# Two-layer diffusion transformer block with Winograd feed-forward and mixed-attention branches

A Trainium2 kernel in Tile, and a series of changes to it. Each change is traced through the code, then its result is given.

The kernel runs two layers over 512 stream tokens and 256 context tokens: a gated feed-forward, a mixer and a second feed-forward, each with adaptive modulation and a layer norm. The token rows sit in six `self.res` tiles, and `turn` transposes them into `self.act` as a high and a low F32R part, from which `mm3` builds each product with three matmuls into PSUM. For `f` from 2 up, `ffn` uses a Winograd scheme on half blocks A11 to A22 and their sums S1 to S4, prepared by the generator `sums`; its output is multiplied by `w_out`, in `branch_out` or, for the last part, in `ffn` itself, and goes through `add` into `self.res`. The modulation matrices are computed by `ada_batch` steps, all but the first two batches interleaved by `ffn` under the key `f`, with the gate rows passing through the DRAM tile `self.mrow`. The generator or callable in `self.behind` scales the residual before the next `add`; the order between engines comes from the tile dependencies that are tracked in program order.

## The inputs

The reference program's inputs, by name, type and shape:

~~~text
x: float32 [1, 512, 1024]
c: float32 [1, 1024]
ctx: float32 [1, 256, 1024]
c_ctx: float32 [1024]
ada_w: float32 [2, 1024, 9216]
ada_b: float32 [2, 9216]
ln_g: float32 [2, 3, 1024]
ln_b: float32 [2, 3, 1024]
ffn1_w_in: float32 [2, 1024, 5632]
ffn1_w_out: float32 [2, 2816, 1024]
mix_w_in: float32 [2, 1024, 2824]
mix_w_out: float32 [2, 1024, 1024]
mix_norm_g: float32 [2, 1024]
swa_sink: float32 [2, 4]
ssd_conv_w: float32 [2, 5, 1, 768]
ssd_conv_b: float32 [2, 768]
ssd_dt_bias: float32 [2, 2, 4]
ssd_A_log: float32 [2, 2, 4]
ssd_D: float32 [2, 4]
gqa_q_norm: float32 [2, 64]
gqa_k_norm: float32 [2, 64]
na_rpb: float32 [2, 4, 15, 31]
ffn2_w_in: float32 [2, 1024, 5632]
ffn2_w_out: float32 [2, 2816, 1024]
~~~

## The kernel

This version passes the check below. Parts that the changes do not touch are left out, as marked.

~~~python
from contextlib import ExitStack
from functools import partial
from itertools import chain, repeat
import numpy as np
import concourse.bass as bass
import concourse.tile as tile
from concourse import mybir
from concourse._compat import with_exitstack
F32 = mybir.dt.float32
F32R = mybir.dt.float32r
I32 = mybir.dt.int32
AF = mybir.ActivationFunctionType
ALU = mybir.AluOpType
AX = mybir.AxisListType
PSUM = bass.MemoryType.PSUM
P = 128
D = 1024
KD = D // P
NX = 512
NCTX = 256
NT = NX + NCTX
XT = (0, 1, 2, 3)
CT = (4, 5)
DEPTH = 2
DFF = 2816
NF = DFF // P
EPS = 1e-5
ALPHA = (2 * DEPTH) ** 0.25
NEG = -1e30
C_A, C_Z, C_XBC, C_C, C_D, C_BDT = 0, 512, 768, 1536, 2048, 2816
K_COS, K_SIN, K_SWA = 0, 256, 768
K_U, K_L, K_GT, K_LT = 1664, 1792, 1920, 2048
K_DT = 2176
K_N = 2184
BY_SUM = (0, 4, 1, 5, 2, 6, 3, 7)
K_ID, K_SEL = K_N, K_N + P
GATES = (2, 5, 8)
N_SLOTS = 2 * len(GATES)
K_ALL = K_SEL + 4 * N_SLOTS
M_IN, M_0, M_3 = 0, 384, 640
M_N = 896
def _constants():
# ... lines 43 to 68 left out
    qc = np.tile(np.arange(16), 8)[:, None]
    for off, b, chunks in ((M_IN, 1, (0, 1, 2)), (M_0, 0, (0, 1)), (M_3, 3, (2, 3))):
        for n, ch in enumerate(chunks):
            kc = 16 * ch + np.tile(np.arange(16), 8)[None]
# ... lines 73 to 75 left out
    return c, m
def bcast(ap, n):
    s = list(ap.shape)
    return ap.unsqueeze(len(s)).to_broadcast(s + [n])
def bcast1(ap, n):
    s = list(ap.shape)
    return ap.unsqueeze(1).to_broadcast([s[0], n] + s[1:])
# ... lines 83 to 102 left out
class Block:
    def __init__(self, ctx, tc, t, out):
# ... lines 105 to 107 left out
        pool = lambda name, **kw: ctx.enter_context(tc.tile_pool(name=name, **kw))
# ... lines 109 to 115 left out
    def name(self, s):
        self.n += 1
        return f"{s}_{self.n}"
    def sb(self, pool, shape, tag, dt=F32, **kw):
        return pool.tile([P] + list(shape), dt, tag=tag, name=self.name(tag), **kw)
    def ps1(self):
        return self.p1.tile([P, 512], F32, tag="ps1", name=self.name("ps1"))
    def psp(self):
        return self.pp.tile([P, 512], F32, tag="psp", name=self.name("psp"))
    def ps2(self):
        return self.p2.tile([P, 2, 512], F32, tag="ps2", name=self.name("ps2"))
    def pool(self, name, **kw):
        kw.setdefault("bufs", 1)
        return self.tc.tile_pool(name=self.name(name), reuse_waits="tile", **kw)
# ... lines 130 to 145 left out
    def conditioning(self):
        nc, t, keep = self.nc, self.t, self.keep
        self.ident, self.sel = self.sb(keep, [P], "ident"), self.sb(keep, [4 * N_SLOTS], "sel")
        nc.sync.dma_start(self.ident, t["consts"][:, K_ID:K_ID + P])
        nc.sync.dma_start(self.sel, t["consts"][:, K_SEL:K_ALL])
        ada_b = t["ada_b"].rearrange("l (n c) -> l n c", c=P)
        ps = self.turned([t["c"].rearrange("o (k c) -> (o k) c", c=P), t["c_ctx"].rearrange("(k c) -> k c", c=P),
                          ada_b[0]], None)
        n = 2 * (N_SLOTS - 1)
        self.cs = self.sb(keep, [KD, 32 + n], "cs")
        nc.vector.memset(self.cs, 0.0)
        nc.scalar.activation(self.cs[:, :, n:n + 2], ps[:, :16].rearrange("p (s k) -> p k s", s=2), AF.Silu)
        self.ada_bT = [self.sb(keep, [72], "adabT0")]
        nc.vector.tensor_copy(self.ada_bT[0], ps[:, 16:88])
        self.mT = self.sb(keep, [DEPTH, 9, KD, 2], "mT")
        self.mrow = self.tc.dram_tile([DEPTH, 3, 2, D], F32, name="mrow")
    def constants(self):
        nc, t, keep = self.nc, self.t, self.keep
        self.ada_bT.append(self.turned([t["ada_b"].rearrange("l (n c) -> l n c", c=P)[1]], "adabT1"))
        self.ones = self.sb(keep, [P], "ones")
        nc.vector.memset(self.ones, 1.0)
        self.zero = self.sb(keep, [1], "zero")
        nc.vector.memset(self.zero, 0.0)
        ln = self.turned([t["ln_g"].rearrange("l i (k c) -> (l i k) c", c=P),
                          t["ln_b"].rearrange("l i (k c) -> (l i k) c", c=P)], "lnT")
        self.ln_gT = ln[:, 0:48].rearrange("p (l i k) -> p l i k", l=2, i=3)
        self.ln_bT = ln[:, 48:96].rearrange("p (l i k) -> p l i k", l=2, i=3)
        sm = self.turned([t["mix_norm_g"].rearrange("l (k c) -> (l k) c", c=P),
                          t["ssd_conv_w"].rearrange("l w o (k c) -> (l w o k) c", c=P),
                          t["ssd_conv_b"].rearrange("l (k c) -> (l k) c", c=P)], "smT")
        self.normT = sm[:, 0:16].rearrange("p (l k) -> p l k", l=2)
        self.convwT = sm[:, 16:76].rearrange("p (l w k) -> p l w k", l=2, w=5)
        self.convbT = sm[:, 76:88].rearrange("p (l k) -> p l k", l=2)
        def spread(name, pat, n, tag):
            v = self.sb(keep, [n], tag)
            nc.sync.dma_start(v, t[name].rearrange(pat).unsqueeze(0).to_broadcast([P, n]))
            return v
        self.dtb = spread("ssd_dt_bias", "l d h -> (l d h)", 16, "dtb").rearrange("p (l e) -> p l e", l=2)
        self.A = spread("ssd_A_log", "l d h -> (l d h)", 16, "Aneg")
        nc.scalar.activation(self.A, self.A, AF.Exp)
        nc.vector.tensor_scalar_mul(self.A, self.A, -1.0)
        self.A = self.A.rearrange("p (l e) -> p l e", l=2)
        dd = spread("ssd_D", "l h -> (l h)", 8, "ssdd").rearrange("p (l k a) -> p l k a", l=2, k=2)
        self.Dp = self.sb(keep, [2, 2], "Dp")
        for a_ in range(2):
            nc.vector.tensor_copy(self.Dp[64 * a_:64 * a_ + 64], dd[64 * a_:64 * a_ + 64, :, :, a_])
        self.sink = spread("swa_sink", "l h -> (l h)", 8, "sink").rearrange("p (l h) -> p l h", l=2)
        self.nsink = self.sb(keep, [2, 4], "nsink")
        nc.vector.tensor_scalar_mul(self.nsink, self.sink, -1.0)
    def ada_batch(self, l, ns, pool, at_once=()):
        nc, t = self.nc, self.t
        gates = ns[0] // 2 in GATES
        slots = [2 * GATES.index(n // 2) + n % 2 for n in ns] if gates else range(len(ns))
        state = {}
        def chunk(i, hf):
            if i == 0 and hf == 0:
                state["ps"] = self.ps1()
            ps = state["ps"]
            c0 = 2 * (N_SLOTS - 1 - slots[i])
            at = 4 * hf
            for j in range(len(at_once[i][hf]) if at_once else 2):
                w = at_once[i][hf][j] if at_once else self.sb(pool, [2, 512], "araw")
                kk, at = at, at + w.shape[1]
                nc.sync.dma_start(w, t["ada_w"][l, kk * P:at * P, ns[i] * 512:(ns[i] + 1) * 512]
                                  .rearrange("(k p) c -> p k c", p=P))
                for k in range(kk, at):
                    g = k % 4
                    nc.tensor.matmul(ps[32 * g:32 * g + 32, :], lhsT=self.cs[:, k, c0:c0 + 32], rhs=w[:, k - kk, :],
                                     start=i == 0 and k < 4, stop=i == len(ns) - 1 and k >= 4)
            if hf and i == len(ns) - 1:
                place(ps)
        def place(ps):
            rows = self.sb(pool, [512], "arow", bufs=1)
            nc.scalar.copy(rows, ps)
            p2 = self.ps1()
            if gates:
                for n, s in zip(ns, slots):
                    nc.sync.dma_start(rows[16 + s:17 + s, :], t["ada_b"][l:l + 1, n * 512:(n + 1) * 512])
                m = 2 * N_SLOTS
                nc.tensor.matmul(p2[:m, :], lhsT=self.sel[:, m:], rhs=rows, start=True, stop=True)
                nc.vector.tensor_copy(rows[:m], p2[:m, :])
                for n, s in zip(ns, slots):
                    nc.sync.dma_start(self.mrow[l, n // 6, :, n % 2 * 512:(n % 2 + 1) * 512], rows[2 * s:2 * s + 2])
                return
            m = 2 * len(ns)
            for j in range(4):
                nc.tensor.matmul(p2[:, m * j:m * j + m], lhsT=rows[:, j * P:(j + 1) * P], rhs=self.sel[:, :m],
                                 start=True, stop=True)
            src = p2[:, :4 * m].rearrange("p (j n s) -> p n j s", j=4, s=2)
            for i, n in enumerate(ns):
                k0 = 4 * (n % 2)
                nc.vector.tensor_tensor(self.mT[:, l, n // 2, k0:k0 + 4, :], src[:, i],
                                        bcast(self.ada_bT[l][:, 4 * n:4 * n + 4], 2), op=ALU.add)
        return [partial(chunk, i, hf) for i in range(len(ns)) for hf in range(2)]
    def mod_affine(self, l, i, halves=((0, KD),), into=None):
        nc = self.nc
        nl, m = (l + 1, 0) if i == 2 else (l, 3 * (i + 1))
        gs, bs = into or (self.sb(self.keep, [2, KD], tag, bufs=2) for tag in ("affg", "affb"))
        for lo, hi in halves:
            g, b = gs[:, :, lo:hi], bs[:, :, lo:hi]
            sh, sc = (self.mT[:, nl, m + j, lo:hi].rearrange("p k s -> p s k") for j in (0, 1))
            nc.vector.tensor_scalar(g, sc, 1.0, None, op0=ALU.add)
            if i < 0:
                nc.vector.tensor_copy(b, sh)
            else:
                nc.vector.tensor_tensor(b, g, bcast1(self.ln_bT[:, l, i, lo:hi], 2), op=ALU.mult)
                nc.vector.tensor_tensor(b, b, sh, op=ALU.add)
                nc.vector.tensor_tensor(g, g, bcast1(self.ln_gT[:, l, i, lo:hi], 2), op=ALU.mult)
        return gs, bs
    def weights(self, src, shape):
        a, b = shape
        raw = self.sb(self.wp, [1024], "wraw", bufs=2)[:, :a * b].rearrange("p (a b) -> p a b", a=a)
        self.nc.sync.dma_start(raw, src)
        n = min(a, 512 // b)
        return [w for i in range(0, a, n) for w in self.split_slot(raw[:, i:i + n])]
    def split_slot(self, raw, slot=None):
        _, a, b = raw.shape
        h, lo = (z[:, :a * b].rearrange("p (a b) -> p a b", a=a) for z in slot or (
            self.sb(self.wp, [512], x, F32R, bufs=6) for x in ("wh", "wl")))
        self.nc.scalar.copy(h, raw)
        self.nc.vector.tensor_tensor(lo, raw, h.bitcast(F32), op=ALU.subtract)
        return [(h[:, i], lo[:, i]) for i in range(a)]
    def mm3(self, out, a, b, start, stop):
        mm = self.nc.tensor.matmul
        mm(out, lhsT=a[0], rhs=b[0], start=start, stop=False)
        mm(out, lhsT=a[0], rhs=b[1], start=False, stop=False)
        return mm(out, lhsT=a[1], rhs=b[0], start=False, stop=stop)
    def xk(self, k, lo, hi):
        return self.act[0][:, k, lo:hi], self.act[1][:, k, lo:hi]
    def open_res(self):
        self.res_cm = self.pool("res")
        p = self.res_cm.__enter__()
        self.res = [self.sb(p, [D], f"res{i}") for i in range(6)]
    def close_res(self):
        self.res_cm.__exit__(None, None, None)
    def load_streams(self, tiles):
        t = self.t
        for i in tiles:
            src = t["x"][0, i * P:(i + 1) * P] if i < 4 else t["ctx"][0, (i - 4) * P:(i - 3) * P]
            self.nc.sync.dma_start(self.res[i], src)
    def scale_input(self, pool, tiles):
        for r in self.res:
            self.nc.vector.tensor_scalar(r, r, ALPHA, None, op0=ALU.mult)
            yield
    def spill_res(self, n):
        self.away = self.tc.dram_tile([n, P, D], F32, name=self.name("away"))
        for i in range(n):
            self.nc.sync.dma_start(self.away[i], self.res[i])
    def fetch_res(self, n):
        for i in range(n):
            self.nc.sync.dma_start(self.res[i], self.away[i])
    def new_sums(self, pool, tiles):
        self.half = n = len(tiles) * P // 2
        self.y = [self.sb(pool, [2 * n], f"S{k}") for k in range(KD)]
    def turn(self, tiles, aff, ks=range(KD)):
        nc = self.nc
        s = 0 if tiles[0] < 4 else 1
        n = len(tiles) * P
        lo = tiles[0] * P
        g, b = aff
        for k in ks:
            ps = self.ps1()
            for i, t in enumerate(tiles):
                nc.tensor.transpose(ps[:, i * P:(i + 1) * P], self.res[t][:, k * P:(k + 1) * P], self.ident)
            y = self.y[k][:, lo:lo + n]
            nc.scalar.activation(y, ps[:, :n], AF.Identity, scale=g[:, s, k:k + 1], bias=b[:, s, k:k + 1])
            h, l = self.xk(k, lo, lo + n)
            (nc.scalar.copy if k % 2 else nc.vector.tensor_copy)(h, y)
            nc.vector.tensor_tensor(l, y, h.bitcast(F32), op=ALU.subtract)
    def rsqrt(self, tmp, x, n, mul=1.0):
        nc = self.nc
# ... lines 317 to 324 left out
        return r
    def stats(self, t, dh, tmp, gain=None):
        nc = self.nc
        z = self.res[t]
# ... lines 329 to 334 left out
        if gain or t % 2 == 0:
            self.mv = self.sb(tmp, [2, 2], "bnmv", bufs=2)
        mv = self.mv[:, 0 if gain else t % 2]
        nc.vector.bn_aggr(mv, st.rearrange("p a b -> p (a b)"))
        if gain and t == 3:
            nc.vector.scalar_tensor_tensor(z, z, mv[:, 0:1], gain[0], op0=ALU.subtract, op1=ALU.mult)
            r = self.rsqrt(tmp, mv[:, 1:2], 1)
            for lo, hi in ((0, 512), (512, D)):
                y = z[:, lo:hi]
                nc.vector.scalar_tensor_tensor(y, y, r, gain[1][:, lo:hi], op0=ALU.mult, op1=ALU.add)
                nc.sync.dma_start(self.out[0, t * P:(t + 1) * P, lo:hi], y)
            return
        if not gain and t % 2 == 0:
            return
        tiles = (t,) if gain else (t - 1, t)
        n = len(tiles)
        r = self.rsqrt(tmp, self.mv[:, :n, 1], n)
        m = self.sb(tmp, [2], "bnm", bufs=2)[:, :n]
        nc.vector.scalar_tensor_tensor(m, self.mv[:, :n, 0], -1.0, r, op0=ALU.mult, op1=ALU.mult)
        for i, u in enumerate(tiles):
            for lo, hi in ((0, 512), (512, D)) if gain else ((0, D),):
                y = self.res[u][:, lo:hi]
                nc.scalar.activation(y, y, AF.Identity, scale=r[:, i:i + 1], bias=m[:, i:i + 1])
                if gain:
                    engine = nc.vector if t == 2 and lo else nc.gpsimd
                    for x, op in zip(gain, (ALU.mult, ALU.add)):
                        engine.tensor_tensor(y, y, x[:, lo:hi], op=op)
                    nc.sync.dma_start(self.out[0, t * P:(t + 1) * P, lo:hi], y)
    def gain(self, l, i, tmp, tags):
        gb = [self.sb(tmp, [D], tag) for tag in tags]
        for x, name in zip(gb, ("ln_g", "ln_b")):
            self.nc.sync.dma_start(x, self.t[name][l, i].unsqueeze(0).to_broadcast([P, D]))
        return gb
    def rescale(self, l, i, tmp, tiles=XT + CT, tags=("mrow0", "mrow1")):
        nc = self.nc
        gb = self.gain(l, i, self.side or tmp, tags)
        for x in gb:
            nc.scalar.mul(x, x, ALPHA)
        for lo, hi in ((0, 512), (512, D)):
            for t in tiles:
                for x, op in zip(gb, (ALU.mult, ALU.add)):
                    r = self.res[t][:, lo:hi]
                    nc.vector.tensor_tensor(r, r, x[:, lo:hi], op=op)
            yield
    def add(self, t, dh, acc, mrow, tmp, norm, gain=None):
        nc = self.nc
        y = self.sb(tmp, [512], "tmp", bufs=2)
        nc.vector.tensor_tensor(y, acc, mrow[0 if t < 4 else 1][:, dh * 512:(dh + 1) * 512], op=ALU.mult)
        r = self.res[t][:, dh * 512:(dh + 1) * 512]
        nc.vector.tensor_tensor(r, r, y, op=ALU.add)
        if norm:
            self.stats(t, dh, tmp, gain)
    def branch_out(self, l, i, tiles, steps, a_of, w_of, mrow, tmp, todo=None):
        chunks = [k for s in steps for k in s]
        self.bn = {}
        norm = todo is not None
        for dh in range(2):
            lead = steps if not (norm and dh) else steps[:-3]
            acc = {}
            if lead:
                acc[0], acc[1] = self.psp(), self.psp()
                two = self.ps2(), self.ps2()
                for t in tiles[2:]:
                    acc[t] = two[t % 2][:, t // 2 - 1]
            for s in lead:
                w = w_of(s, dh)
                for j, k in enumerate(s):
                    for t in tiles:
                        self.mm3(acc[t], a_of(k, t), w[j], k == chunks[0], k == chunks[-1])
            if lead is steps:
                for t in tiles:
                    self.add(t, dh, acc[t], mrow, tmp, norm)
                continue
            w = {s: w_of(s, dh) for s in steps[-3:]}
            last = [(k, w[s][j]) for s in steps[-3:] for j, k in enumerate(s)]
            for t in tiles:
                for k, wk in last:
                    end = self.mm3(acc[t], a_of(k, t), wk, k == chunks[0], k == chunks[-1])
                    if k == chunks[-2]:
                        self.follow(todo, t - 2, end)
                self.add(t, dh, acc[t], mrow, tmp, norm)
            self.follow(todo, tiles[-1], end)
        if norm:
            self.behind = partial(self.rescale, l, i)
    def follow(self, todo, upto, end):
        with self.tc.issue_after(end.ins):
            for t in [t for t in todo if t <= upto]:
                todo.pop(t)()
    def turns(self, aff, tmp, tiles):
        self.new_sums(tmp, tiles)
        first = XT if CT[0] in tiles else XT[:2]
        rest = tiles[len(first):]
        return {first[-1]: lambda: self.turn(first, aff), rest[-1]: lambda: self.turn(rest, aff, BY_SUM)}
    def mod_rows(self, l, which, pool, streams):
        rows = []
        for s in streams:
            r = self.sb(pool, [D], f"mrow{s}")
            self.nc.sync.dma_start(r, self.mrow[l, which, s].unsqueeze(0).to_broadcast([P, D]))
            rows.append(r)
        return rows
    def left(self, name):
        n = self.half
        if name in ("S2", "S3", "S4"):
            return [tuple(z[:, int(name[1]) - 2] for z in s) for s in self.S]
        k0, lo = {"A11": (0, 0), "A12": (4, 0), "S1": (0, n), "A21": (0, n), "A22": (4, n)}[name]
        return [self.xk(k0 + k, lo, lo + n) for k in range(4)]
    def sums(self, pool):
        nc = self.nc
        n = self.half
        self.S = []
        x = [z[:, i] for z in (self.sb(pool, [2, 512], "wrax", bufs=2)[:, :, :n] for _ in range(2)) for i in range(2)]
        sub = partial(nc.vector.tensor_tensor, op=ALU.subtract)
        def split(to, z):
            nc.scalar.copy(to[0], z)
            sub(to[1], z, to[0].bitcast(F32))
        for k in range(4):
            (a11, a21), (a12, a22) = ((y[:, :n], y[:, n:]) for y in (self.y[k], self.y[k + 4]))
            s3, s2 = (self.sb(pool, [512], "tmp", bufs=2)[:, :n] if k % 2 else self.sb(pool, [n], tag)
                      for tag in ("e1", "e2"))
            s4 = self.sb(pool, [n], "e0")
            nc.gpsimd.tensor_tensor(x[k], a21, a22, op=ALU.add)
            sub(s3, a11, a21)
            sub(s2, a22, s3)
            sub(s4, a12, s2)
            self.S.append([self.sb(pool, [3, n], f"S{i}", F32R) for i in (k, k + 4)])
            for at, z in ((1, s3), (0, s2), (2, s4)):
                split([y[:, at] for y in self.S[k]], z)
            if k % 2:
                yield
        for to, z in zip(self.left("A21"), x):
            split(to, z)
        yield
    def plain_weights(self, l, w_in, f, j):
        c0 = j * DFF + f * P
        return self.weights(w_in[l, :, c0:c0 + P].rearrange("(k p) c -> p k c", p=P), (KD, P))
    def ffn_weights(self, l, w_in, f, pool):
        nc = self.nc
        where, tag = ((self.wp, "wraw"), (pool, "wrax"))[f % 2]
        x, y = (self.sb(where, [2, 4, P], tag, bufs=2) for _ in range(2))
        w = {}
        for kk, raw in enumerate((x, y)):
            for j in range(2):
                c0 = j * DFF + f * P
                nc.sync.dma_start(raw[:, j], w_in[l, kk * 512:(kk + 1) * 512, c0:c0 + P]
                                  .rearrange("(k p) c -> p k c", p=P))
        tt = nc.gpsimd.tensor_tensor
        def put(name, src):
            w[name] = self.split_slot(src)
        put("B11", x[:, 0])
        tt(x[:, 1], y[:, 1], x[:, 1], op=ALU.subtract)
        tt(x[:, 0], x[:, 1], x[:, 0], op=ALU.add)
        put("B21", y[:, 0])
        put("T2", x[:, 0])
        put("B22", y[:, 1])
        put("T3", x[:, 1])
        tt(y[:, 0], y[:, 0], x[:, 0], op=ALU.subtract)
        put("T4", y[:, 0])
        tt(y[:, 1], y[:, 1], x[:, 0], op=ALU.subtract)
        put("T1", y[:, 1])
        return w
    def ffn(self, l, w_in, w_out, which, i, with_ctx, pool, after, parts, extra=None, final=False, early=()):
        nc = self.nc
        early = list(early)
        extra = extra or {}
        mrow = None
        tiles = XT + CT if with_ctx else XT
        n = self.half
        room = max(hi - lo for lo, hi in parts)
        add = partial(nc.vector.tensor_tensor, op=ALU.add)
        mult = partial(nc.vector.tensor_tensor, op=ALU.mult)
        def plain(gate_up, cols):
            for k in BY_SUM if cols[0] else range(KD):
                for out, w in gate_up:
                    self.mm3(out, w[k], self.xk(k, *cols), k == 0, k == KD - 1)
        def gated(z, g):
            nc.scalar.activation(g, z[0], AF.Silu)
            mult(g, z[1], g)
        def store(g, f, lo):
            gh, gl = gT[0][:, f - lo], gT[1][:, f - lo]
            nc.scalar.copy(gh, g)
            nc.vector.tensor_tensor(gl, g, gh.bitcast(F32), op=ALU.subtract)
        def first(late):
            load = lambda f, j: early.pop(0) if early else self.plain_weights(l, w_in, f, j)
            m = NX if with_ctx else n
            x, c = (0, m), (m, 2 * n)
            px = [self.ps2()[:, :, :m] for f in range(2)]
            pc = [self.psp()[:, :2 * (2 * n - m)].rearrange("p (j c) -> p j c", j=2) for f in range(2)]
            by_row = lambda p: p.rearrange("p j c -> j p c")
            w = [load(0, 0), load(0, 1)]
            plain([(px[0][:, j], w[j]) for j in range(2)], x)
            w.append(load(1, 0))
            plain([(px[1][:, 0], w[2])], x)
            g = self.sb(pool, [2 * n], "ffg")
            gated(by_row(px[0]), g[:, :m])
            for j in range(2):
                plain([(pc[0][:, j], w[j])], c)
            plain([(pc[1][:, 0], w[2])], c)
            gated(by_row(pc[0]), g[:, m:])
            store(g, 0, 0)
            next(late)
            w.append(load(1, 1))
            g = self.sb(pool, [2 * n], "ffg")
            plain([(pc[1][:, 1], w[3])], c)
            gated(by_row(pc[1]), g[:, m:])
            plain([(px[1][:, 1], w[3])], x)
            gated(by_row(px[1]), g[:, :m])
            store(g, 1, 0)
            next(late)
            next(late)
        def product(out, w, a):
            for k, (wk, ak) in enumerate(zip(w, self.left(a))):
                self.mm3(out, wk, ak, k == 0, k == 3)
            return out
        def winograd(f, g, rest):
            w = self.ffn_weights(l, w_in, f, pool)
            p1 = self.sb(pool, [n], "e0")
            nc.scalar.copy(p1, product(self.psp()[:, :n], w["B11"], "A11"))
            u, c12 = (self.sb(pool, [n], t) for t in ("e1", "e2"))
            add(g[:, :n], product(self.psp()[:, :n], w["B21"], "A12"), p1)
            nc.scalar.activation(g[:, :n], g[:, :n], AF.Silu)
            one, two = self.ps2()[:, :, :n], self.ps2()[:, :, :n]
            add(u, product(one[:, 0], w["T2"], "S2"), p1)
            add(c12, product(two[:, 0], w["B22"], "S4"), u)
            for e in rest:
                e()
            add(u, product(one[:, 1], w["T3"], "S3"), u)
            add(p1, product(two[:, 1], w["T4"], "A22"), u)
            nc.scalar.activation(g[:, n:], p1, AF.Silu)
            p5 = product(self.psp()[:, :n], w["T1"], "S1")
            add(c12, p5, c12)
            add(u, p5, u)
            mult(g[:, :n], g[:, :n], c12)
            mult(g[:, n:], g[:, n:], u)
        for lo, hi in parts:
            gT = tuple(self.sb(pool, [room, 2 * n], x, F32R) for x in ("gTh", "gTl"))
            if lo == 0:
                first(self.sums(pool))
            for f in range(max(lo, 2), hi):
                todo = extra.get(f, ())
                for e in todo[:1]:
                    e()
                g = self.sb(pool, [2 * n], "ffg")
                winograd(f, g, todo[1:])
                store(g, f, lo)
            if lo == 0:
                for _ in self.behind(pool, tiles):
                    pass
            if mrow is None:
                mrow = self.mod_rows(l, which, pool, (0, 1) if with_ctx else (0,))
            a_of = lambda f, t: tuple(g[:, f - lo, t * P:(t + 1) * P] for g in gT)
            if hi < NF:
                self.branch_out(
                    l, i, tiles, [(f, f + 1) for f in range(lo, hi, 2)], a_of,
                    lambda s, dh: self.weights(w_out[l, s[0] * P:(s[0] + 2) * P, dh * 512:(dh + 1) * 512]
                                               .rearrange("(j p) c -> p j c", p=P), (2, 512)),
                    mrow, pool)
                continue
            todo = self.turns(after(), pool, tiles) if after else {}
            self.bn = {}
            gain = self.gain(l, i, pool, ("mrow1", "mrow2")) if final else None
            w = []
            for f in range(lo, hi):
# ... lines 597 to 599 left out
                if f == lo + 3:
                    slots = zip(*[[z[:, :512], z[:, 512:]] for z in (self.sb(pool, [D], "wrax", F32R, bufs=2)
                                                                     for _ in range(2))])
                w.append([self.split_slot(raw[:, dh * 512:(dh + 1) * 512].unsqueeze(1), slot)[0]
                          for dh, slot in enumerate(slots)])
            for t in tiles:
                if t % 3 == 0:
                    pair = self.ps2(), self.ps2()
                two = [self.psp(), self.psp()] if t % 3 == 2 else [x[:, t % 3] for x in pair]
                for dh in range(2):
                    for f in range(lo, hi):
                        end = self.mm3(two[dh], a_of(f, t), w[f - lo][dh], f == lo, f == hi - 1)
                        if dh and f == hi - 2:
                            self.follow(todo, t - 2, end)
                    self.add(t, dh, two[dh], mrow, pool, True, gain)
            self.follow(todo, tiles[-1], end)
            if not final:
                self.behind = partial(self.rescale, l, i)
    def project_channels(self, l, c0, ctx, two=None):
        w = self.weights(self.t["mix_w_in"][l, :, c0:c0 + P].rearrange("(k p) c -> p k c", p=P), (KD, P))
        px = self.psp() if two is None else two[:, 0]
        for k in range(KD):
            self.mm3(px, w[k], self.xk(k, 0, NX), k == 0, k == KD - 1)
        pc = None
        if ctx:
            pc = self.psp() if two is None else two[:, 1]
            for k in range(KD):
                self.mm3(pc[:, :NCTX], w[k], self.xk(k, NX, NT), k == 0, k == KD - 1)
        return px, pc
    def to_tokens(self, src, lo, hi, ps):
        for t in range(lo, hi):
            self.nc.tensor.transpose(ps[:, (t - lo) * P:(t - lo + 1) * P], src[:, t * P:(t + 1) * P], self.ident)
        return ps[:, :(hi - lo) * P]
    def to_channels(self, src, dst, ps):
        n = src.shape[1]
        for t in range(n):
            self.nc.tensor.transpose(ps[:, t * P:(t + 1) * P], src[:, t], self.ident)
        self.nc.scalar.copy(dst, ps[:, :n * P])
# ... lines 638 to 648 left out
    def tables(self):
        r = lambda k, n: self.cst[:, k:k + 64 * n].rearrange("p (t d) -> p t d", t=n)
        return r(K_COS, 4), r(K_SIN, 8)
# ... lines 652 to 661 left out
    def column(self, tmp, px, pc):
        y = self.sb(tmp, [NT], "pcol", bufs=2)
        self.nc.scalar.copy(y[:, :NX], px)
        if pc is not None:
            self.nc.vector.tensor_copy(y[:, NX:], pc[:, :NCTX])
        return y
    def values(self, v, y):
        for lo, hi in ((0, 4), (4, 6)):
            ps = self.to_tokens(y, lo, hi, self.psp())
            self.nc.vector.tensor_copy(v[:, lo:hi], ps.rearrange("p (t c) -> p t c", c=P))
# ... lines 672 to 674 left out
        def then(dst, y):
            two = self.ps2()
            ps = self.to_tokens(y, 0, 4, two[:, 0]).rearrange("p (t h d) -> p t h d", t=4, h=2)
            self.to_channels(self.rope(ps, cos, sin, tmp), dst[:, :NX], two[:, 1])
        def take(dst, px, pc):
            if pc is not None:
                self.nc.vector.tensor_copy(dst[:, NX:], pc[:, :NCTX])
            return self.column(tmp, px, None)
# ... lines 683 to 685 left out
    def project_gqa(self, l, last, qkv, tmp):
        nc = self.nc
        qT, kT, v = qkv
        cos, sin = self.tables()
        def tables(gain):
            tc_, ts_ = (self.sb(tmp, [4 + 4 * i, 64], f"tab{i}") for i in range(2))
            nc.gpsimd.tensor_tensor(tc_, cos, bcast1(gain, 4), op=ALU.mult)
# ... lines 693 to 725 left out
        def take(dst, px, pc):
            d = self.sb(tmp, [NT], "pcol", bufs=2) if dst is None else dst
            nc.scalar.copy(d[:, :NX].rearrange("p (b r c) -> p r b c", b=4, r=8),
                           px.rearrange("p (r b c) -> p r b c", b=4, r=8))
            if pc is not None:
                nc.vector.tensor_copy(d[:, NX:], pc[:, :NCTX])
            return d
# ... lines 733 to 788 left out
    def na_bias(self, l, pool, tmp):
        nc = self.nc
        T = self.sb(pool, [4, 384], "naT")
# ... lines 792 to 803 left out
        return T0, T, T, T3
    def move(self, to, src):
        self.nc.sync.dma_start(to.bitcast(F32), src.bitcast(F32))
    def split_keys(self, k, parts):
# ... lines 808 to 824 left out
    def split_pair(self, q, k, at, last, out, pair, tmp):
        ks = self.split_keys(k, at[2:])
        yield
        self.split_queries(q, at[:2], (0, NX) if last else (0, NX, NT), tmp)
        out[pair] = at[:2], ks
        yield
# ... lines 831 to 835 left out
        def scores(at, lo, hi):
            for i, part in enumerate(k):
                nc.tensor.matmul(ps[:, at:at + hi - lo], lhsT=q, rhs=part[:, lo:hi], start=i == 0, stop=i == 1)
        def low(lo, hi, add, init):
            nc.vector.tensor_tensor_reduce(out=p[:, lo:hi], in0=ps[:, lo:hi], in1=add, scale=-0.125, scalar=init,
                                           op0=ALU.add, op1=ALU.min, accum_out=top)
# ... lines 842 to 942 left out
    def begin_group(self):
        self.gss = self.sb(self.keep, [12], "gss", bufs=2)
# ... lines 945 to 970 left out
    def place_group(self, group, y, last):
        n = NX if last else NT
        for i in range(2):
            h, lo = self.act[0][:, 2 * group + i, :n], self.act[1][:, 2 * group + i, :n]
            self.nc.scalar.copy(h, y[:, i, :n])
            self.nc.gpsimd.tensor_tensor(lo, y[:, i, :n], h.bitcast(F32), op=ALU.subtract)
# ... lines 977 to 994 left out
    def ssd(self, l, last, tmp):
        nc = self.nc
        U, L, GT, LT = (self.cst[:, k:k + P] for k in (K_U, K_L, K_GT, K_LT))
# ... lines 998 to 1061 left out
        def chunk_out(t):
# ... lines 1063 to 1073 left out
            E = self.sb(tmp, [2, 2, P], "segE", bufs=1)
            nc.scalar.activation(E.rearrange("p g r c -> p (g r c)"), seg, AF.Exp)
            G = self.ps1()
# ... lines 1077 to 1123 left out
    def finish_ssd(self, l, last, pool):
        self.begin_group()
        for i in range(2):
            self.group_chunk(l, 1, i, self.zs[:, i], self.zs, last, pool)
            yield
        self.end_group(self.zs, last, pool)
        yield
    def mixer(self, l, last):
        qkv = lambda pool, x, k, v: (self.sb(pool, [2, NT], x + "qT"), self.sb(pool, k, x + "kT"), self.sb(pool, v, x + "v"))
        with self.pool("mix") as mix:
# ... lines 1134 to 1145 left out
            with self.pool("att") as att:
# ... lines 1147 to 1154 left out
                def split_a(pair):
                    self.split_queries(a[0][:, pair], za, (0, 256, NX) if last else (0, 256, NX, NT), mix)
                    return za, ka
# ... lines 1158 to 1182 left out
                at = [z[:, i] for i in (6, 7) for z in self.act] + [two[:, 0], two[:, 1]]
                od = out("yf")
                side_by_side(self.attention(l, "d", d[2], ds.get, *od, last, bias, att, mix), n,
                             chain(repeat(None, 1), self.finish(l, "c", 2, *oc, last, att),
                                   self.split_pair(d[0][:, 1], d[1][:, 1], at, last, ds, 1, mix), repeat(None, 5)), 10)
                for _ in self.finish(l, "d", 3, *od, last, att):
                    pass
    def merge(self, l, last, tmp):
        tiles = XT if last else XT + CT
        for _ in self.behind(tmp, tiles, ("mrow1", "mrow2") if last else ("mrow0", "mrow1")):
            pass
        mrow = self.mod_rows(l, 1, tmp, (0,) if last else (0, 1))
        self.branch_out(
            l, 1, tiles, [(k, k + 1) for k in range(0, KD, 2)],
            lambda k, t: self.xk(k, t * P, (t + 1) * P),
            lambda s, dh: self.weights(self.t["mix_w_out"][l, s[0] * P:(s[0] + 2) * P, dh * 512:(dh + 1) * 512]
                                       .rearrange("(j p) c -> p j c", p=P), (2, 512)),
            mrow, tmp, self.turns(self.mod_affine(l, 1), tmp, tiles))
@with_exitstack
def tile_diffusion_block(ctx: ExitStack, tc: tile.TileContext, t, out):
    b = Block(ctx, tc, t, out)
    b.open_res()
    layers(b, t)
    b.close_res()
def layers(b, t):
    x_parts = ((0, 6), (6, 12), (12, 18), (18, 22))
    c_parts = ((0, 4), (4, 8), (8, 12), (12, 16), (16, 18), (18, 22))
    with b.pool("ff") as fp, b.pool("ada", bufs=2) as ap:
        b.small = fp
        b.conditioning()
        two = lambda tag, **kw: b.sb(fp, [2, 512], tag, **kw)
        w = [two(f"S{k}") for k in range(KD)]
        for e in b.ada_batch(0, (0, 2), ap, ((w[0:2], w[2:4]), (w[4:6], w[6:8]))):
            e()
        b.new_sums(fp, XT + CT)
        b.load_streams(XT)
        aff = b.mod_affine(0, -1, ((0, 4),))
        b.turn(XT, aff, range(4))
        early = [b.plain_weights(0, t["ffn1_w_in"], 0, j) for j in range(2)]
        w = [([b.sb(fp, [4, 512], x)], y) for x, y in (("gTh", [two("mrow0"), two("mrow1")]),
                                                       ("gTl", [two("wrax", bufs=2) for _ in range(2)]))]
        for i, e in enumerate(b.ada_batch(0, (1, 3), ap, w)):
            if i == 2:
                early.append(b.plain_weights(0, t["ffn1_w_in"], 1, 0))
            e()
        b.load_streams(CT)
        b.mod_affine(0, -1, ((4, 8),), aff)
        b.turn(XT, aff, range(4, 8))
        b.turn(CT, aff, BY_SUM)
        b.constants()
        b.behind = b.scale_input
        ada = {}
        steps = [e for ns in ((4, 5), (6, 7, 8, 9), (10, 11, 16, 17), (12, 13, 14, 15)) for e in b.ada_batch(0, ns, ap)]
        for j, e in enumerate(steps):
            ada.setdefault(2 + j // 2 if j < 4 else 4 + (j - 4) * 18 // 24, []).append(e)
        b.ffn(0, t["ffn1_w_in"], t["ffn1_w_out"], 0, 0, True, fp, lambda: b.mod_affine(0, 0), c_parts, ada,
              early=early)
        b.spill_res(6)
    b.close_res()
    b.mixer(0, False)
    b.open_res()
    b.fetch_res(6)
    with b.pool("ff") as fp:
        side = ExitStack()
        b.side = side.enter_context(b.pool("gain"))
        b.merge(0, False, fp)
        def aside():
            side.close()
            ap = side.enter_context(b.pool("ada", bufs=2))
            steps = [e for ns in ((0, 1, 2, 3), (6, 7, 8, 9), (12, 13, 14, 15), (4, 5, 10, 11, 16, 17))
                     for e in b.ada_batch(1, ns, ap)]
            for n, e in enumerate(steps):
                ada.setdefault(4 + n // 2, []).append(e)
        def after():
            side.close()
            b.side = side.enter_context(b.pool("gain"))
            return b.mod_affine(0, 2)
        ada = {4: [aside]}
        b.ffn(0, t["ffn2_w_in"], t["ffn2_w_out"], 2, 2, True, fp, after, c_parts, ada)
        def after():
            side.close()
            b.side = None
            return b.mod_affine(1, 0)
        b.ffn(1, t["ffn1_w_in"], t["ffn1_w_out"], 0, 0, True, fp, after, c_parts)
        b.spill_res(4)
    b.close_res()
    b.mixer(1, True)
    b.open_res()
    b.fetch_res(4)
    with b.pool("ff") as fp:
        b.merge(1, True, fp)
        b.ffn(1, t["ffn2_w_in"], t["ffn2_w_out"], 2, 2, False, fp, None, x_parts, final=True)
_INS = ['x', 'c', 'ctx', 'c_ctx', 'ada_w', 'ada_b', 'ln_g', 'ln_b', 'ffn1_w_in', 'ffn1_w_out', 'mix_w_in',
        'mix_w_out', 'mix_norm_g', 'swa_sink', 'ssd_conv_w', 'ssd_conv_b', 'ssd_dt_bias', 'ssd_A_log', 'ssd_D',
        'gqa_q_norm', 'gqa_k_norm', 'na_rpb', 'ffn2_w_in', 'ffn2_w_out']
def arrays_of(inputs):
    a = {n: np.ascontiguousarray(inputs[n]) for n in _INS}
    w = a["mix_w_in"]
    at = np.cumsum([0, 256, 128, 128, 256, 768, 8, 256, 128, 128, 256, 256, 256])
    aq, ak, av, bz, bxbc, bdt, cq, ck, cv, dq, dk, dv = (w[:, :, i:j] for i, j in zip(at, at[1:]))
    def heads(q):
        return q.reshape(q.shape[:2] + (2, 2, 64)).transpose(0, 1, 3, 2, 4).reshape(q.shape)
    a["mix_w_in"] = np.concatenate([heads(aq), ak, av, bz, bxbc, heads(cq), ck, cv, dq, dk, dv, bdt], -1)
    r = np.pad(a["na_rpb"], ((0, 0), (0, 0), (0, 0), (16, 16)))
    r = np.stack([r[..., 15 - q:63 - q] for q in range(16)], 1)
    a["na_rpb"] = np.ascontiguousarray(r.reshape(2, 16, 4, 15, 3, 16).transpose(0, 1, 2, 4, 3, 5))
    a["consts"], a["namask"] = _constants()
    return a
def kernel(**inputs):
    import concourse.bacc as _bacc
    from concourse.bass_utils import run_bass_kernel_spmd as _run
    nc = _bacc.Bacc("TRN2", target_bir_lowering=False, num_devices=1)
    arrays, t = {}, {}
    for name, a in arrays_of(inputs).items():
        arrays[f"in_{name}_dram"] = a
        t[name] = nc.dram_tensor(f"in_{name}_dram", a.shape, mybir.dt.from_np(a.dtype), kind="ExternalInput").ap()
    out = nc.dram_tensor("out_0_dram", (1, NX, D), F32, kind="ExternalOutput").ap()
    with tile.TileContext(nc) as tc:
        tile_diffusion_block(tc, t, out)
    r = _run(nc, [arrays], core_ids=[0])
    return r.results[0]["out_0_dram"]
~~~

## The check

Each version is built for the chip and then run in the instruction-level simulator with its race detector on. The run must end, and the outputs must be finite and agree with the reference within bounds. A version can fail by a data race (a PSUM bank conflict among them), a semaphore race, a deadlock, NaN or inf, wrong values, a read of memory that it has not written, or a refusal by the build. The simulator fills memory that was never written with NaN and refuses most reads of bytes that still belong to an earlier tile. Tile gives a tile its slot at its first write; tiles of one tag take their slots in the order in which the code first writes them, while other ready work may be reordered; a deadlock over slots is found when the kernel is built.

## Change 1, to the kernel above

~~~diff
--- before.py
+++ after.py
@@ -283,7 +283,7 @@
         for i in tiles:
             src = t["x"][0, i * P:(i + 1) * P] if i < 4 else t["ctx"][0, (i - 4) * P:(i - 3) * P]
             self.nc.sync.dma_start(self.res[i], src)
-    def scale_input(self, pool, tiles):
+    def scale_input(self, pool):
         for r in self.res:
             self.nc.vector.tensor_scalar(r, r, ALPHA, None, op0=ALU.mult)
             yield
@@ -365,7 +365,7 @@
         for x, name in zip(gb, ("ln_g", "ln_b")):
             self.nc.sync.dma_start(x, self.t[name][l, i].unsqueeze(0).to_broadcast([P, D]))
         return gb
-    def rescale(self, l, i, tmp, tiles=XT + CT, tags=("mrow0", "mrow1")):
+    def rescale(self, l, i, tiles, tmp, tags=("mrow0", "mrow1")):
         nc = self.nc
         gb = self.gain(l, i, self.side or tmp, tags)
         for x in gb:
@@ -415,7 +415,7 @@
                 self.add(t, dh, acc[t], mrow, tmp, norm)
             self.follow(todo, tiles[-1], end)
         if norm:
-            self.behind = partial(self.rescale, l, i)
+            self.behind = partial(self.rescale, l, i, tiles)
     def follow(self, todo, upto, end):
         with self.tc.issue_after(end.ins):
             for t in [t for t in todo if t <= upto]:
@@ -577,7 +577,7 @@
                 winograd(f, g, todo[1:])
                 store(g, f, lo)
             if lo == 0:
-                for _ in self.behind(pool, tiles):
+                for _ in self.behind(pool):
                     pass
             if mrow is None:
                 mrow = self.mod_rows(l, which, pool, (0, 1) if with_ctx else (0,))
@@ -614,7 +614,7 @@
                     self.add(t, dh, two[dh], mrow, pool, True, gain)
             self.follow(todo, tiles[-1], end)
             if not final:
-                self.behind = partial(self.rescale, l, i)
+                self.behind = partial(self.rescale, l, i, tiles)
     def project_channels(self, l, c0, ctx, two=None):
         w = self.weights(self.t["mix_w_in"][l, :, c0:c0 + P].rearrange("(k p) c -> p k c", p=P), (KD, P))
         px = self.psp() if two is None else two[:, 0]
@@ -1189,7 +1189,7 @@
                     pass
     def merge(self, l, last, tmp):
         tiles = XT if last else XT + CT
-        for _ in self.behind(tmp, tiles, ("mrow1", "mrow2") if last else ("mrow0", "mrow1")):
+        for _ in self.behind(tmp, tags=("mrow1", "mrow2") if last else ("mrow0", "mrow1")):
             pass
         mrow = self.mod_rows(l, 1, tmp, (0,) if last else (0, 1))
         self.branch_out(
~~~

The change binds `tiles` into `self.behind` where `branch_out` and `ffn` set it, instead of taking it from the caller, and adapts `scale_input`, `rescale` and `merge`. Two things are to be checked: whether every `self.res` tile that `rescale` touches from `merge(1, True, fp)` has been written by `fetch_res(4)`, and whether `tiles`, `tmp` and `tags` reach the intended parameters at each `self.behind` call.

`fetch_res(4)` loops over `range(n)` with `n` equal to 4, so after the last `open_res` only `self.res[0]` to `self.res[3]` are written. The callable that `merge(1, True, fp)` runs was set at the end of the preceding `ffn`, called with `with_ctx` True. There `tiles = XT + CT`, so `partial(self.rescale, l, i, tiles)` carries six indices. `merge` still computes `XT` for itself but no longer hands it over. In the first half `rescale` goes through 0 to 3 and then 4, where the multiply reads `self.res[4][:, 0:512]`. Between `close_res` and `open_res` that space served the pools of `mixer(1, True)`, and nothing has written the new tile.

The parameters do line up: the partial fills `l`, `i` and `tiles`, each caller supplies `tmp`, `merge` names `tags`, and `scale_input` takes one argument.

The printed lines that follow work on `XT` only, so a chip would leave these products unread. The simulator's rule is what is broken, by a read of bytes that are still an earlier tile's.

Verdict: it reads memory that it has not written, or goes out of bounds.

Result: the version read memory that it had not written, or went out of bounds.

~~~text
RuntimeError: Attempt to read data for sbuf tensor res4_4630_23894 (id: 3426) accessed memory that's potentially conflicting with
  - akT_4343_22821 (line 120, id: 3266)
~~~

## Change 2, to the kernel above

~~~diff
--- before.py
+++ after.py
@@ -283,11 +283,13 @@
         for i in tiles:
             src = t["x"][0, i * P:(i + 1) * P] if i < 4 else t["ctx"][0, (i - 4) * P:(i - 3) * P]
             self.nc.sync.dma_start(self.res[i], src)
-    def scale_input(self, pool, tiles):
+    def scale_input(self):
         for r in self.res:
             self.nc.vector.tensor_scalar(r, r, ALPHA, None, op0=ALU.mult)
             yield
     def spill_res(self, n):
+        for _ in self.behind:
+            pass
         self.away = self.tc.dram_tile([n, P, D], F32, name=self.name("away"))
         for i in range(n):
             self.nc.sync.dma_start(self.away[i], self.res[i])
@@ -365,16 +367,16 @@
         for x, name in zip(gb, ("ln_g", "ln_b")):
             self.nc.sync.dma_start(x, self.t[name][l, i].unsqueeze(0).to_broadcast([P, D]))
         return gb
-    def rescale(self, l, i, tmp, tiles=XT + CT, tags=("mrow0", "mrow1")):
-        nc = self.nc
-        gb = self.gain(l, i, self.side or tmp, tags)
+    def rescale(self, l, i, tiles, tmp):
+        nc = self.nc
+        gb = self.gain(l, i, self.side or tmp, ("mrow0", "mrow1"))
         for x in gb:
             nc.scalar.mul(x, x, ALPHA)
-        for lo, hi in ((0, 512), (512, D)):
-            for t in tiles:
+        for t in tiles:
+            for lo, hi in ((0, 512), (512, D)):
                 for x, op in zip(gb, (ALU.mult, ALU.add)):
                     r = self.res[t][:, lo:hi]
-                    nc.vector.tensor_tensor(r, r, x[:, lo:hi], op=op)
+                    nc.gpsimd.tensor_tensor(r, r, x[:, lo:hi], op=op)
             yield
     def add(self, t, dh, acc, mrow, tmp, norm, gain=None):
         nc = self.nc
@@ -415,7 +417,9 @@
                 self.add(t, dh, acc[t], mrow, tmp, norm)
             self.follow(todo, tiles[-1], end)
         if norm:
-            self.behind = partial(self.rescale, l, i)
+            self.behind = self.rescale(l, i, tiles, tmp)
+            for _ in XT if len(tiles) == 6 else XT[:3]:
+                next(self.behind)
     def follow(self, todo, upto, end):
         with self.tc.issue_after(end.ins):
             for t in [t for t in todo if t <= upto]:
@@ -489,9 +493,9 @@
         put("T3", x[:, 1])
         tt(y[:, 0], y[:, 0], x[:, 0], op=ALU.subtract)
         put("T4", y[:, 0])
-        tt(y[:, 1], y[:, 1], x[:, 0], op=ALU.subtract)
+        last = tt(y[:, 1], y[:, 1], x[:, 0], op=ALU.subtract)
         put("T1", y[:, 1])
-        return w
+        return w, last
     def ffn(self, l, w_in, w_out, which, i, with_ctx, pool, after, parts, extra=None, final=False, early=()):
         nc = self.nc
         early = list(early)
@@ -546,7 +550,10 @@
                 self.mm3(out, wk, ak, k == 0, k == 3)
             return out
         def winograd(f, g, rest):
-            w = self.ffn_weights(l, w_in, f, pool)
+            w, last = self.ffn_weights(l, w_in, f, pool)
+            if with_ctx or f > 3:
+                with self.tc.issue_after(last.ins):
+                    next(self.behind, None)
             p1 = self.sb(pool, [n], "e0")
             nc.scalar.copy(p1, product(self.psp()[:, :n], w["B11"], "A11"))
             u, c12 = (self.sb(pool, [n], t) for t in ("e1", "e2"))
@@ -577,7 +584,7 @@
                 winograd(f, g, todo[1:])
                 store(g, f, lo)
             if lo == 0:
-                for _ in self.behind(pool, tiles):
+                for _ in self.behind:
                     pass
             if mrow is None:
                 mrow = self.mod_rows(l, which, pool, (0, 1) if with_ctx else (0,))
@@ -614,7 +621,9 @@
                     self.add(t, dh, two[dh], mrow, pool, True, gain)
             self.follow(todo, tiles[-1], end)
             if not final:
-                self.behind = partial(self.rescale, l, i)
+                self.behind = self.rescale(l, i, tiles, pool)
+                for _ in XT:
+                    next(self.behind)
     def project_channels(self, l, c0, ctx, two=None):
         w = self.weights(self.t["mix_w_in"][l, :, c0:c0 + P].rearrange("(k p) c -> p k c", p=P), (KD, P))
         px = self.psp() if two is None else two[:, 0]
@@ -1189,8 +1198,6 @@
                     pass
     def merge(self, l, last, tmp):
         tiles = XT if last else XT + CT
-        for _ in self.behind(tmp, tiles, ("mrow1", "mrow2") if last else ("mrow0", "mrow1")):
-            pass
         mrow = self.mod_rows(l, 1, tmp, (0,) if last else (0, 1))
         self.branch_out(
             l, 1, tiles, [(k, k + 1) for k in range(0, KD, 2)],
@@ -1230,7 +1237,7 @@
         b.turn(XT, aff, range(4, 8))
         b.turn(CT, aff, BY_SUM)
         b.constants()
-        b.behind = b.scale_input
+        b.behind = b.scale_input()
         ada = {}
         steps = [e for ns in ((4, 5), (6, 7, 8, 9), (10, 11, 16, 17), (12, 13, 14, 15)) for e in b.ada_batch(0, ns, ap)]
         for j, e in enumerate(steps):
@@ -1257,7 +1264,7 @@
             side.close()
             b.side = side.enter_context(b.pool("gain"))
             return b.mod_affine(0, 2)
-        ada = {4: [aside]}
+        ada = {3: [aside]}
         b.ffn(0, t["ffn2_w_in"], t["ffn2_w_out"], 2, 2, True, fp, after, c_parts, ada)
         def after():
             side.close()
~~~

The change makes `self.behind` a running generator that rescales one tile per step on GpSimd, drains it in `spill_res` or `ffn`, and schedules `aside` at 3. Two things are to be checked: whether each `self.res` tile is scaled exactly once, after `turn` reads it and before `add` updates it, and whether the `gb` tiles in the "gain" pool outlive every `rescale` step that reads them.

`scale_input` yields six times: `winograd` takes two steps at `f` 2 and 3 and the `lo == 0` drain takes four, after the `turn` calls of `layers` and before the first `add`. Each `rescale` generator is made after `self.follow(todo, tiles[-1], end)`, which pops every remaining `turn`. With six tiles, four steps run there and two in `spill_res` or at `f` 2 and 3. With four tiles, three run there and the last at `f` 4, inside part (0, 6). `merge` scales nothing, because the fetched tiles were scaled before the spill. Each tile is scaled once.

After `merge(0, False, fp)`, `self.res[4]` is scaled at `f` 2. At `f` 3 `todo[:1]` runs `aside`, so `side.close()` precedes the step for `self.res[5]`. The steps of `aside` are keyed `4 + n // 2`, so the "ada" tiles are first written from `f` 4 on, behind the drain. A slot is given at first write, and a release depends on all accessors, this read included. The later "gain" pool closes in `after`, long past its drain.

Verdict: it passes the check.

Result: the version passed the check.

## Change 3, to the kernel above

~~~diff
--- before.py
+++ after.py
@@ -434,8 +434,8 @@
         return rows
     def left(self, name):
         n = self.half
-        if name in ("S2", "S3", "S4"):
-            return [tuple(z[:, int(name[1]) - 2] for z in s) for s in self.S]
+        if name in ("S2", "S3", "S4") or name == "S1" and self.keep_a21:
+            return [tuple(z[:, (int(name[1]) - 2) % 4] for z in s) for s in self.S]
         k0, lo = {"A11": (0, 0), "A12": (4, 0), "S1": (0, n), "A21": (0, n), "A22": (4, n)}[name]
         return [self.xk(k0 + k, lo, lo + n) for k in range(4)]
     def sums(self, pool):
@@ -456,12 +456,12 @@
             sub(s3, a11, a21)
             sub(s2, a22, s3)
             sub(s4, a12, s2)
-            self.S.append([self.sb(pool, [3, n], f"S{i}", F32R) for i in (k, k + 4)])
+            self.S.append([self.sb(pool, [3 + self.keep_a21, n], f"S{i}", F32R) for i in (k, k + 4)])
             for at, z in ((1, s3), (0, s2), (2, s4)):
                 split([y[:, at] for y in self.S[k]], z)
             if k % 2:
                 yield
-        for to, z in zip(self.left("A21"), x):
+        for to, z in zip(self.left("S1"), x):
             split(to, z)
         yield
     def plain_weights(self, l, w_in, f, j):
@@ -499,6 +499,7 @@
         mrow = None
         tiles = XT + CT if with_ctx else XT
         n = self.half
+        self.keep_a21 = not with_ctx
         room = max(hi - lo for lo, hi in parts)
         add = partial(nc.vector.tensor_tensor, op=ALU.add)
         mult = partial(nc.vector.tensor_tensor, op=ALU.mult)
@@ -565,6 +566,11 @@
             add(u, p5, u)
             mult(g[:, :n], g[:, :n], c12)
             mult(g[:, n:], g[:, n:], u)
+        def eight(f, g):
+            w = [self.plain_weights(l, w_in, f, j) for j in range(2)]
+            z = self.ps2()
+            plain([(z[:, j], w[j]) for j in range(2)], (0, 2 * n))
+            gated([z[:, j] for j in range(2)], g)
         for lo, hi in parts:
             gT = tuple(self.sb(pool, [room, 2 * n], x, F32R) for x in ("gTh", "gTl"))
             if lo == 0:
@@ -574,7 +580,10 @@
                 for e in todo[:1]:
                     e()
                 g = self.sb(pool, [2 * n], "ffg")
-                winograd(f, g, todo[1:])
+                if with_ctx or f % 2:
+                    winograd(f, g, todo[1:])
+                else:
+                    eight(f, g)
                 store(g, f, lo)
             if lo == 0:
                 for _ in self.behind(pool, tiles):
@@ -1207,7 +1216,7 @@
 def layers(b, t):
     x_parts = ((0, 6), (6, 12), (12, 18), (18, 22))
     c_parts = ((0, 4), (4, 8), (8, 12), (12, 16), (16, 18), (18, 22))
-    with b.pool("ff") as fp, b.pool("ada", bufs=2) as ap:
+    with b.pool("ff") as fp, b.pool("ada", bufs=4) as ap:
         b.small = fp
         b.conditioning()
         two = lambda tag, **kw: b.sb(fp, [2, 512], tag, **kw)
@@ -1234,7 +1243,7 @@
         ada = {}
         steps = [e for ns in ((4, 5), (6, 7, 8, 9), (10, 11, 16, 17), (12, 13, 14, 15)) for e in b.ada_batch(0, ns, ap)]
         for j, e in enumerate(steps):
-            ada.setdefault(2 + j // 2 if j < 4 else 4 + (j - 4) * 18 // 24, []).append(e)
+            ada.setdefault(2 + j if j < 2 else 4 + (j - 2) * 18 // 12, []).append(e)
         b.ffn(0, t["ffn1_w_in"], t["ffn1_w_out"], 0, 0, True, fp, lambda: b.mod_affine(0, 0), c_parts, ada,
               early=early)
         b.spill_res(6)
@@ -1248,11 +1257,11 @@
         b.merge(0, False, fp)
         def aside():
             side.close()
-            ap = side.enter_context(b.pool("ada", bufs=2))
+            ap = side.enter_context(b.pool("ada", bufs=4))
             steps = [e for ns in ((0, 1, 2, 3), (6, 7, 8, 9), (12, 13, 14, 15), (4, 5, 10, 11, 16, 17))
                      for e in b.ada_batch(1, ns, ap)]
             for n, e in enumerate(steps):
-                ada.setdefault(4 + n // 2, []).append(e)
+                ada.setdefault(4 + n, []).append(e)
         def after():
             side.close()
             b.side = side.enter_context(b.pool("gain"))
@@ -1291,7 +1300,7 @@
 def kernel(**inputs):
     import concourse.bacc as _bacc
     from concourse.bass_utils import run_bass_kernel_spmd as _run
-    nc = _bacc.Bacc("TRN2", target_bir_lowering=False, num_devices=1)
+    nc = _bacc.Bacc("TRN2", target_bir_lowering=False, num_devices=1, dynamic_dma_scratch_size=8192)
     arrays, t = {}, {}
     for name, a in arrays_of(inputs).items():
         arrays[f"in_{name}_dram"] = a
~~~

The change computes even `f` of the context-free `ffn` with `eight`, gives S1 its own slot in `self.S`, and alters the `ada` keys, its buffers and the DMA scratch size. Two things are to be checked: whether `self.act` still holds A21 whenever `eight` reads columns `n` to `2 * n`, and whether every `ada_batch` step gets a key that the `f` loop of `ffn` visits.

In the context-free `ffn`, `keep_a21` is True, so `left("S1")` takes index `(1 - 2) % 4`, which is 3, of tiles allocated as `[4, n]`. `sums` writes there and `product(..., w["T1"], "S1")` reads there. Columns `n` to `2 * n` of `self.act` therefore keep A21, and `eight` reads the right operand.

`ada_batch` still returns two steps per entry of `ns`, so the batch (4, 5) has four steps and the four batches 28. Their keys are 2 and 3 for `j` 0 and 1, then 4 for `j` 2 and `4 + 18 // 12`, which is 5, for `j` 3. Within that batch only the fourth step calls `place(ps)`, which writes `self.mrow[0, 0]`.

`c_parts` opens with (0, 4): the loop visits 2 and 3, and then `mod_rows(l, which, pool, (0, 1))` loads `self.mrow[0, 0, s]`. No step has written it, so every element of the broadcast read is NaN. From `j` 14 on the keys also reach 22 and beyond, which no `f` visits, but this load comes before those steps are missed.

Verdict: it produces NaN or inf.

Result: the version produced NaN or inf.

~~~text
NonfiniteError: mrow_109 has 131072 nan elements, 100%
~~~

## Change 4, to the kernel above

~~~diff
--- before.py
+++ after.py
@@ -236,7 +236,12 @@
                 k0 = 4 * (n % 2)
                 nc.vector.tensor_tensor(self.mT[:, l, n // 2, k0:k0 + 4, :], src[:, i],
                                         bcast(self.ada_bT[l][:, 4 * n:4 * n + 4], 2), op=ALU.add)
-        return [partial(chunk, i, hf) for i in range(len(ns)) for hf in range(2)]
+        def both(i):
+            for hf in range(2):
+                chunk(i, hf)
+        if at_once:
+            return [partial(chunk, i, hf) for i in range(len(ns)) for hf in range(2)]
+        return [partial(both, i) for i in range(len(ns))]
     def mod_affine(self, l, i, halves=((0, KD),), into=None):
         nc = self.nc
         nl, m = (l + 1, 0) if i == 2 else (l, 3 * (i + 1))
@@ -434,8 +439,8 @@
         return rows
     def left(self, name):
         n = self.half
-        if name in ("S2", "S3", "S4"):
-            return [tuple(z[:, int(name[1]) - 2] for z in s) for s in self.S]
+        if name in ("S2", "S3", "S4") or name == "S1" and self.keep_a21:
+            return [tuple(z[:, (int(name[1]) - 2) % 4] for z in s) for s in self.S]
         k0, lo = {"A11": (0, 0), "A12": (4, 0), "S1": (0, n), "A21": (0, n), "A22": (4, n)}[name]
         return [self.xk(k0 + k, lo, lo + n) for k in range(4)]
     def sums(self, pool):
@@ -456,12 +461,12 @@
             sub(s3, a11, a21)
             sub(s2, a22, s3)
             sub(s4, a12, s2)
-            self.S.append([self.sb(pool, [3, n], f"S{i}", F32R) for i in (k, k + 4)])
+            self.S.append([self.sb(pool, [3 + self.keep_a21, n], f"S{i}", F32R) for i in (k, k + 4)])
             for at, z in ((1, s3), (0, s2), (2, s4)):
                 split([y[:, at] for y in self.S[k]], z)
             if k % 2:
                 yield
-        for to, z in zip(self.left("A21"), x):
+        for to, z in zip(self.left("S1"), x):
             split(to, z)
         yield
     def plain_weights(self, l, w_in, f, j):
@@ -499,6 +504,7 @@
         mrow = None
         tiles = XT + CT if with_ctx else XT
         n = self.half
+        self.keep_a21 = not with_ctx
         room = max(hi - lo for lo, hi in parts)
         add = partial(nc.vector.tensor_tensor, op=ALU.add)
         mult = partial(nc.vector.tensor_tensor, op=ALU.mult)
@@ -565,6 +571,11 @@
             add(u, p5, u)
             mult(g[:, :n], g[:, :n], c12)
             mult(g[:, n:], g[:, n:], u)
+        def eight(f, g):
+            w = [self.plain_weights(l, w_in, f, j) for j in range(2)]
+            z = self.ps2()
+            plain([(z[:, j], w[j]) for j in range(2)], (0, 2 * n))
+            gated([z[:, j] for j in range(2)], g)
         for lo, hi in parts:
             gT = tuple(self.sb(pool, [room, 2 * n], x, F32R) for x in ("gTh", "gTl"))
             if lo == 0:
@@ -574,7 +585,10 @@
                 for e in todo[:1]:
                     e()
                 g = self.sb(pool, [2 * n], "ffg")
-                winograd(f, g, todo[1:])
+                if with_ctx or f % 2:
+                    winograd(f, g, todo[1:])
+                else:
+                    eight(f, g)
                 store(g, f, lo)
             if lo == 0:
                 for _ in self.behind(pool, tiles):
@@ -1207,7 +1221,7 @@
 def layers(b, t):
     x_parts = ((0, 6), (6, 12), (12, 18), (18, 22))
     c_parts = ((0, 4), (4, 8), (8, 12), (12, 16), (16, 18), (18, 22))
-    with b.pool("ff") as fp, b.pool("ada", bufs=2) as ap:
+    with b.pool("ff") as fp, b.pool("ada", bufs=4) as ap:
         b.small = fp
         b.conditioning()
         two = lambda tag, **kw: b.sb(fp, [2, 512], tag, **kw)
@@ -1234,7 +1248,7 @@
         ada = {}
         steps = [e for ns in ((4, 5), (6, 7, 8, 9), (10, 11, 16, 17), (12, 13, 14, 15)) for e in b.ada_batch(0, ns, ap)]
         for j, e in enumerate(steps):
-            ada.setdefault(2 + j // 2 if j < 4 else 4 + (j - 4) * 18 // 24, []).append(e)
+            ada.setdefault(2 + j if j < 2 else 4 + (j - 2) * 18 // 12, []).append(e)
         b.ffn(0, t["ffn1_w_in"], t["ffn1_w_out"], 0, 0, True, fp, lambda: b.mod_affine(0, 0), c_parts, ada,
               early=early)
         b.spill_res(6)
@@ -1248,11 +1262,11 @@
         b.merge(0, False, fp)
         def aside():
             side.close()
-            ap = side.enter_context(b.pool("ada", bufs=2))
+            ap = side.enter_context(b.pool("ada", bufs=4))
             steps = [e for ns in ((0, 1, 2, 3), (6, 7, 8, 9), (12, 13, 14, 15), (4, 5, 10, 11, 16, 17))
                      for e in b.ada_batch(1, ns, ap)]
             for n, e in enumerate(steps):
-                ada.setdefault(4 + n // 2, []).append(e)
+                ada.setdefault(4 + n, []).append(e)
         def after():
             side.close()
             b.side = side.enter_context(b.pool("gain"))
@@ -1291,7 +1305,7 @@
 def kernel(**inputs):
     import concourse.bacc as _bacc
     from concourse.bass_utils import run_bass_kernel_spmd as _run
-    nc = _bacc.Bacc("TRN2", target_bir_lowering=False, num_devices=1)
+    nc = _bacc.Bacc("TRN2", target_bir_lowering=False, num_devices=1, dynamic_dma_scratch_size=8192)
     arrays, t = {}, {}
     for name, a in arrays_of(inputs).items():
         arrays[f"in_{name}_dram"] = a
~~~

The change merges the two halves of each later `ada_batch` chunk into one step, rekeys those steps, adds `eight` for even `f` without context, and resizes buffers. Two things are to be checked: whether every merged step has a key that `ffn` visits before its `mT` or `mrow` result is read, and whether `sums` and `product` share an S1 location that leaves A21 in `self.act` intact for `eight`.

With `both`, a batch has one step per entry of `ns`, so the first `ffn` has 2 + 4 + 4 + 4 = 14. `j` 0 and 1 get keys 2 and 3, so `place` writes `self.mrow[0, 0]` at `f` 3, just before `mod_rows`. The other batches end at keys 8, 14 and 20, ahead of `mod_affine(0, 0)`, which follows `f` 21, and of `merge`. `aside` files 18 steps under 4 to 21. Key 4 is the list that holds `aside`, so `todo[1:]` picks up the first of them. All 18 run before `after` and the layer-1 readers.

For S1, `sums` writes and `product` reads through the same `left("S1")`, index 3 of the `[4, n]` tiles while `keep_a21` is True. A21 in `self.act` is untouched, so `plain(..., (0, 2 * n))` multiplies the true 512 columns.

`eight` puts its two chains into `z[:, 0]` and `z[:, 1]`, 512 fp32 each, one bank apiece. The Trainium skill's "PSUM — Partial Sum Buffer" says a first matmul clears only its own bank's bits. `eight` skips `todo[1:]`, but that `ffn` has no `extra`.

Verdict: it passes the check.

Result: the version passed the check.

## Change 5, on top of change 4

~~~diff
--- before.py
+++ after.py
@@ -439,8 +439,8 @@
         return rows
     def left(self, name):
         n = self.half
-        if name in ("S2", "S3", "S4") or name == "S1" and self.keep_a21:
-            return [tuple(z[:, (int(name[1]) - 2) % 4] for z in s) for s in self.S]
+        if name in ("S2", "S3", "S4"):
+            return [tuple(z[:, int(name[1]) - 2] for z in s) for s in self.S]
         k0, lo = {"A11": (0, 0), "A12": (4, 0), "S1": (0, n), "A21": (0, n), "A22": (4, n)}[name]
         return [self.xk(k0 + k, lo, lo + n) for k in range(4)]
     def sums(self, pool):
~~~

The change removes the `keep_a21` case from `left`, so that "S1" always resolves through `xk`, while `sums` still allocates the fourth slot and `eight` remains. Two things are to be checked: whether `sums` writes S1 where `product(..., w["T1"], "S1")` reads it, and whether columns `n` to `2 * n` of `self.act` hold A21 for `k` below 4 when `eight` calls `plain`.

`sums` ends with `for to, z in zip(self.left("S1"), x)`, and `x[k]` is `a21` plus `a22`. `left("S1")` now falls to the table entry (0, n), that is `self.xk(k0 + k, lo, lo + n)` for `k` 0 to 3. `product(..., w["T1"], "S1")` resolves to the same columns, so the odd `f` still read the sum they need. The fourth slot of the `self.S` tiles is neither written nor read.

Those columns are also A21's only place in `self.act`. In the context-free `ffn`, `n` is 256. `first` draws three steps from `sums`, and the third overwrites columns 256 to 511 for `k` 0 to 3 before the loop reaches `f` 2.

`eight` then runs for the even `f` from 2 to 20, ten of the 22 chunks, and `plain` reads `self.xk(k, 0, 512)` for all eight `k`. For tokens 256 to 511 it finds A21 + A22 in place of A21 for `k` 0 to 3, and A22 as before for `k` 4 to 7. The gate and up values of 1280 of 2816 hidden channels are wrong for half the tokens, and they enter the final output through `w_out`.

Verdict: it gives wrong values.

Result: the version gave wrong values.

~~~text
output 0 (1, 512, 1024): relative error 2.088e-02 (under 2e-2 is asked for); farthest at (0, 395, 972): 1.2407891750335693 for 0.8889182806015015
~~~
